# A change to a kernel

A Trainium2 kernel in raw Bass. Each change is traced through the code before it is run; then its result is given, and at the end why.

## The inputs

From the reference program:

~~~python
D_MODEL = 2048
BATCH = 1
SEQ = 256
DEPTH = 1
ATTN_HEADS = 16
ATTN_HEAD_DIM = 128
ATTN_W = ATTN_HEADS * ATTN_HEAD_DIM
SSM_HEADS = 32
SSM_HEAD_DIM = 64
SSM_W = SSM_HEADS * SSM_HEAD_DIM
MIX_W = ATTN_W + SSM_W
SSM_GROUPS = 8
SSM_HEADS_PER_GROUP = SSM_HEADS // SSM_GROUPS
SSM_STATE = 128
CONV_WIDTH = 5
CONV_DIM = SSM_W + 2 * SSM_GROUPS * SSM_STATE
CHUNK = 128
IN_W = 3 * ATTN_W + SSM_W + CONV_DIM + 2 * SSM_HEADS
DILATED_PATTERNS = ((128, 1), (512, 4), (2048, 16))
BLK = 64
NUM_BUCKETS = 32
MAX_DISTANCE = 1024
NEG_INF = -1e30
D_FF = 4 * D_MODEL
EPS = 1e-6
kernel_name = "hybrid_dilated_attn_ssd_block"
_drawn_inputs = setup_inputs
def setup_inputs(seed: int = 0) -> dict:
    key = jax.random.key(seed)
    ks = jax.random.split(key, 20)
    f32 = jnp.float32
    nrm = lambda k, shape, s: jax.random.normal(k, shape, f32) * s
    dt0 = jnp.exp(jax.random.uniform(ks[8], (DEPTH, 2, SSM_HEADS), f32,
                                     math.log(1e-3), math.log(1e-1)))
    return {
        "x": nrm(ks[0], (BATCH, SEQ, D_MODEL), 1.0),
        "norm_mix_g": 1.0 + nrm(ks[1], (DEPTH, D_MODEL), 0.02),
        "w_in": nrm(ks[2], (DEPTH, D_MODEL, IN_W), D_MODEL ** -0.5),
        "q_norm_g": 1.0 + nrm(ks[3], (DEPTH, ATTN_HEAD_DIM), 0.02),
        "k_norm_g": 1.0 + nrm(ks[4], (DEPTH, ATTN_HEAD_DIM), 0.02),
        "rel_bias": nrm(ks[5], (NUM_BUCKETS, ATTN_HEADS), 0.5),
        "conv_w": nrm(ks[6], (DEPTH, CONV_WIDTH, CONV_DIM), CONV_WIDTH ** -0.5),
        "conv_b": nrm(ks[7], (DEPTH, CONV_DIM), 0.01),
        "dt_bias": dt0 + jnp.log(-jnp.expm1(-dt0)),
        "a_log": jnp.log(jax.random.uniform(ks[9], (DEPTH, 2, SSM_HEADS), f32, 1.0, 16.0)),
        "d_skip": 1.0 + nrm(ks[10], (DEPTH, SSM_HEADS), 0.1),
        "ssd_norm_g": 1.0 + nrm(ks[11], (DEPTH, SSM_W), 0.02),
        "w_out": nrm(ks[12], (DEPTH, MIX_W, D_MODEL), MIX_W ** -0.5),
        "norm_mlp_g": 1.0 + nrm(ks[13], (DEPTH, D_MODEL), 0.02),
        "w_up": nrm(ks[14], (DEPTH, D_MODEL, D_FF), D_MODEL ** -0.5),
        "w_down": nrm(ks[15], (DEPTH, D_FF, D_MODEL), D_FF ** -0.5),
    }
def setup_inputs(seed=0):
    import zlib
    import numpy as np
    out = dict(_drawn_inputs(seed))
    spreads = {}
    factors = {'norm_mix_g': 2.921,
     'q_norm_g': 8.0,
     'k_norm_g': 8.0,
     'conv_b': 5.512,
     'ssd_norm_g': 4.533,
     'norm_mlp_g': 3.404}
    for name, (base, spread) in spreads.items():
        noise = np.random.default_rng([zlib.crc32(name.encode()), seed]).standard_normal(out[name].shape)
        drawn = base * np.exp(spread * noise) if base else spread * noise
        out[name] = __import__('jax').numpy.asarray(drawn.astype(out[name].dtype))
    for name, factor in factors.items():
        out[name] = (out[name] * factor).astype(out[name].dtype)
    return out
~~~

## The kernel

This version passes the check below. Parts that the changes do not touch are left out, as marked.

~~~python
import math
from contextlib import ExitStack
import numpy as np
import concourse.bass as bass
from concourse import mybir
P = 128
SEQ, D_MODEL, D_FF = 256, 2048, 8192
HEADS, HEAD_DIM = 16, 128
SSM_HEADS, SSM_DIM, GROUPS = 32, 64, 8
PER_GROUP = SSM_HEADS // GROUPS
CONV_DIM = 4096
TAPS = 5
# ... lines 13 to 38 left out
                         * np.float32(nb - max_exact)).astype(np.int32)
    return (rel > 0) * nb + np.where(n < max_exact, n, np.minimum(large, nb - 1))
def bias_constants():
    rel = np.arange(512) - (SEQ - 1)
    table = np.zeros((BUCKETS + 1, 512), np.float32)
    table[t5_bucket(rel), np.arange(512)] = 1.0
    count = sum(((np.abs(rel) <= window // 2) & (rel % step == 0)).astype(int) for window, step in PATTERNS)
    table[BUCKETS] = np.where(count > 0, np.log(np.maximum(count, 1)), -1e30)
    return table
def build(nc, x, norm_mix_g, w_in, q_norm_g, k_norm_g, rel_bias, conv_w, conv_b, dt_bias, a_log,
          d_skip, ssd_norm_g, w_out, norm_mlp_g, w_up, w_down, bias_table, out):
    f32, f32r = mybir.dt.float32, mybir.dt.float32r
    ALU, ACT, AX = mybir.AluOpType, mybir.ActivationFunctionType, mybir.AxisListType
    ds = bass.ds
    ctx = ExitStack()
    w_in_v = w_in[0].rearrange("(t p) n -> p t n", p=P)
    w_out_v = w_out[0].rearrange("(t p) n -> p t n", p=P)
    w_up_v = w_up[0].rearrange("(t p) n -> p t n", p=P)
    w_down_v = w_down[0].rearrange("(t p) n -> p t n", p=P)
    x_v = x[0].rearrange("(t p) (n c) -> p t n c", p=P, c=UNIT)
    out_v = out[0].rearrange("(t p) (n c) -> p t n c", p=P, c=UNIT)
    rel_rows = nc.dram_tensor("rel_rows", [HEADS, 512], f32).ap()
    rel_tiles = nc.dram_tensor("rel_tiles", [P, HEADS, ROW], f32).ap()
    decay_rows = nc.dram_tensor("decay_rows", [64, SEQ], f32).ap()
    with ctx:
        words = (nc.sbuf_usable_end - nc.sbuf_base - 64) // 32 * 8
        ctx.enter_context(nc.sbuf_tensor("arena", [P, words], f32))
        end = nc.sbuf_base
        top = [end - 4 * words]
        def place(name, shape, dt=f32, at=None):
            size = 4 * int(np.prod(shape[1:]))
            offset = top[0] if at is None else at
            if at is None:
                top[0] += (size + 31) // 32 * 32
                assert top[0] <= end, (name, top[0], end)
            return nc.alloc_sbuf_tensor_at(name, shape, dt, offset=offset)
        act_base = top[0]
        actT_hi = place("actT_hi", [P, KT, SEQ], f32r)
        actT_lo = place("actT_lo", [P, KT, SEQ], f32r)
        xres = place("xres", [P, 4, TT, UNIT], f32, at=act_base)
        cat_base = top[0]
        cat_hi = place("cat_hi", [P, 2 * KT, SEQ], f32r)
        cat_lo = place("cat_lo", [P, 2 * KT, SEQ], f32r)
        hid_hi = place("hid_hi", [P, KT, SEQ], f32r, at=cat_base)
        hid_lo = place("hid_lo", [P, KT, SEQ], f32r, at=cat_base + KT * SEQ * 4)
        raw = [place(f"raw{j}", [P, KC, UNIT]) for j in range(CH)]
        w_hi = [place(f"w_hi{j}", [P, KC, UNIT], f32r) for j in range(RING)]
# ... lines 86 to 91 stand in the diff
        small = place("small", [P, 48])
        halfneg = place("halfneg", [P, 8])
        dskip = place("dskip", [P, 16])
        dskip_all = place("dskip_all", [P, SSM_HEADS])
        tokp = place("tokp", [P, 5, 64])
        phase = top[0]
        x_in = place("x_in", [P, TT, D_MODEL], at=cat_base)
        junk = place("junk", [P, D_MODEL], at=cat_base + 16384)
        rowsA = place("rowsA", [P, P], at=cat_base + 24576)
        rowsB = place("rowsB", [114, P], at=cat_base + 25088)
        relw = place("relw", [BUCKETS + 1, HEADS], at=cat_base + 25600)
        reltab = place("reltab", [BUCKETS + 1, 512], at=cat_base + 25664)
        relout = place("relout", [HEADS, 512], at=cat_base + 27712)
        junk2 = place("junk2", [P, D_MODEL], at=phase + 16384)
        rs_row = place("rs_row", [P, SEQ], at=phase + 24576)
        rs_diag = place("rs_diag", [P, TT, P], at=phase + 25600)
        xg = [place(f"xg{i}", [P, KC, SEQ], at=phase + 2048 * i) for i in range(2)]
        ssd = [cat_base, cat_base + 16384, cat_base + 32768, cat_base + 32768 + 16384]
        def at_of(cursor, size):
            offset = cursor[0]
            cursor[0] += size
            return offset
        lo1 = [cat_base + 32768]
        dt_raw = place("dt_raw", [P, KT, 64], at=at_of(lo1, 4096))
# ... lines 116 to 121 stand in the diff
        xtok = place("xtok", [P, TT, SEQ], at=at_of(lo2, 2048))
        mean_sq = place("mean_sq", [P, SEQ], at=at_of(lo2, 1024))
# ... lines 124 to 129 stand in the diff
        cbm = place("cbm", [P, 6, P], at=at_of(hi1, 3072))
        mix = [place(f"mix{i}", [P, 6, P], at=at_of(hi1, 3072)) for i in range(PER_GROUP)]
        decay = place("decay", [P, 2, PER_GROUP, SEQ], at=at_of(hi1, 8192))
# ... lines 133 to 139 stand in the diff
        lo4 = [cat_base + 32768 + 16384]
        dtv = {n: place("dt_" + n, [64, SEQ], at=at_of(lo4, 1024))
               for n in ("v", "e", "r", "z", "z2", "p", "soft", "a")}
        prefix = place("prefix", [64, TT, P + 1], at=at_of(lo4, 1088))
        dt_rows = place("dt_rows", [64, 5, P], at=at_of(lo4, 2560))
        dtcol = place("dtcol", [64, 8], at=at_of(lo4, 64))
        one_row = place("one_row", [64, P], at=at_of(lo4, 512))
        qk_n = [place(n, [P, TT, UNIT], at=cat_base + 32768 * i + 12288) for i, n in enumerate(("q_n", "k_n"))]
        att = [phase]
        sq_tmp = place("sq_tmp", [P, TT, UNIT], at=at_of(att, 4096))
        v_hi, v_lo = (place(n, [P, TT, UNIT], f32r, at=at_of(att, 4096)) for n in ("v_hi", "v_lo"))
        qkT_hi, qkT_lo = (place(n, [P, 4, 2, SEQ], f32r, at=at_of(att, 8192)) for n in ("qkT_hi", "qkT_lo"))
        bias_t = [place(f"bias_t{i}", [P, ROW], at=at_of(att, 4 * ROW)) for i in range(2)]
        prob = [place(f"prob{i}", [P, TT, SEQ], at=at_of(att, 2048)) for i in range(2)]
        pT_hi, pT_lo = (place(n, [P, TT, SEQ], f32r, at=at_of(att, 2048)) for n in ("pT_hi", "pT_lo"))
        soft = place("soft", [P, 2, 4, TT], at=at_of(att, 64))
        qk_s = small[:, 8:32].rearrange("p (a h) -> p a h", a=3)
        assert att[0] <= end
        mlp = [phase + 4096]
        acc = place("acc", [P, 4, TT, UNIT], at=at_of(mlp, 16384))
        sq_junk = place("sq_junk", [P, UNIT], at=at_of(mlp, 2048))
        relu_t = place("relu_t", [P, 4, SEQ], at=at_of(mlp, 4096))
        relu_sq = place("relu_sq", [P, 4, SEQ], at=at_of(mlp, 4096))
        ssum = place("ssum", [P, TT, 4], at=at_of(mlp, 32))
        inv_ms = place("inv_ms", [P, 3, TT], at=at_of(mlp, 32))
        assert mlp[0] <= end
        psum = ctx.enter_context(nc.psum_tensor("psum", [P, 8, UNIT], f32))
        M0, M1 = psum[:, 6, :], psum[:, 7, :]
        def bank_pair(n):
            return psum[:, 2 * n:2 * n + 2, :]
        def tiles(n):
            return bank_pair(n).rearrange("p b (t s) -> p (b t) s", t=2)
        def sem(name):
            return ctx.enter_context(nc.semaphore(name))
# ... lines 174 to 180 stand in the diff
        x_sq, x_sq_dve, x_ms, x_rs, rs_diagonal, rs_spread, rs_row_in = (sem(n) for n in (
            "x_sq", "x_sq_dve", "x_ms", "x_rs", "rs_diagonal", "rs_spread", "rs_row_in"))
        params_t, params_ready, rel_done, rel_copied, rel_stored = (sem(n) for n in (
            "params_t", "params_ready", "rel_done", "rel_copied", "rel_stored"))
        xt_done, xg_ready, xh_ready, xl_ready = (sem(n) for n in ("xt_done", "xg_ready", "xh_ready", "xl_ready"))
        dt_hi_ready, dt_lo_ready, dt_done, dt_act, dt_step, dt_tok, decay_stored = (sem(n) for n in (
            "dt_hi_ready", "dt_lo_ready", "dt_done", "dt_act", "dt_step", "dt_tok", "decay_stored"))
        m0_free, m1_free = sem("m0_free"), sem("m1_free")
        xbc_in, conv_step, conv_tanh, xbc_ready = (sem(n) for n in (
            "xbc_in", "conv_step", "conv_tanh", "xbc_ready"))
        decay_in = sem("decay_in")
        args_ready, decays_ready, scaled, mix_ready, y_done = (sem(n) for n in (
            "args_ready", "decays_ready", "scaled", "mix_ready", "y_done"))
        x_transposed, xtok_ready, cb_done, cb_masked = (sem(n) for n in (
            "x_transposed", "xtok_ready", "cb_done", "cb_masked"))
        gated, gate_squared, norm_summed, ln_ready, rn_ready, newton_step, normed, ssd_hi, ssd_lo = (sem(n) for n in (
            "gated", "gate_squared", "norm_summed", "ln_ready", "rn_ready", "newton_step", "normed", "ssd_hi", "ssd_lo"))
        z_tanh, z_ready = sem("z_tanh"), sem("z_ready")
        qk_sq, qk_ss, qk_ms, qk_rs, qk_normed, v_high, v_low = (sem(n) for n in (
            "qk_sq", "qk_ss", "qk_ms", "qk_rs", "qk_normed", "v_high", "v_low"))
        bias_in = [sem(f"bias_in{i}") for i in range(2)]
        qk_transposed, qkT_ready, scores, logits, neg_max, probs, recip, p_normed = (sem(n) for n in (
            "qk_transposed", "qkT_ready", "scores", "logits", "neg_max", "probs", "recip", "p_normed"))
        qkT_high, pT_high = sem("qkT_high"), sem("pT_high")
        p_transposed, pT_ready, pv_done, att_hi, att_lo = (sem(n) for n in (
            "p_transposed", "pT_ready", "pv_done", "att_hi", "att_lo"))
        xres_in, added, squared_mid, mid_step = sem("xres_in"), sem("added"), sem("squared_mid"), sem("mid_step")
        relu_done, relu_squared, hid_hi_s, hid_lo_s, down_added, out_stored = (sem(n) for n in (
            "relu_done", "relu_squared", "hid_hi_s", "hid_lo_s", "down_added", "out_stored"))
        block = ctx.enter_context(nc.Block())
        def positive(count):
            return not isinstance(count, int) or count > 0
        def wait_low(eng, U, j):
            if j in DVE_CHUNKS:
                eng.wait_ge(lo_dve, len(DVE_CHUNKS) * U + DVE_CHUNKS.index(j) + 1)
            else:
                eng.wait_ge(lo_pool, len(POOL_CHUNKS) * U + POOL_CHUNKS.index(j) + 1)
        MIX_UNITS = 24
        OUT_U = MIX_UNITS
        MLP_U = OUT_U + 8
        @block.sync
        def _(sp):
            def load(U, j, pieces):
                if positive(U):
                    wait_low(sp, U - 1, j)
                at = 0
                for src in pieces:
# ... lines 228 to 319 left out
        def _(pool):
            pool.memset(ident[:, :], 1.0).then_inc(consts, 1)
            pool.memset(ones[:, :], 1.0).then_inc(consts, 1)
# ... lines 323 to 327 left out
            pool.memset(conv_in[:, :, :, SEQ + 2:SEQ + 4], 0.0).then_inc(consts, 1)
            pool.memset(dtcol[:, 3:4], 1.0).then_inc(consts, 1)
            pool.memset(mask[:, :, :], 1.0).then_inc(consts, 1)
            pool.wait_ge(consts, 10)
            pool.memset(dtcol[0:32, 3:4], -1.0).then_inc(consts, 1)
            pool.wait_ge(consts, 11)
            pool.affine_select(out=ident[:, :], in_=ident[:, :], compare_op=ALU.is_equal, fill=0.0, base=0,
                               pattern=[[-1, P]], channel_multiplier=1).then_inc(pool_masks, 1)
            for i in (0, 2):
                pool.affine_select(out=mask[:, i, :], in_=mask[:, i, :], compare_op=ALU.is_ge, fill=0.0, base=0,
                                   pattern=[[1, P]], channel_multiplier=-1).then_inc(pool_masks, 1)
            for i in (3, 5):
                pool.affine_select(out=mask[:, i, :], in_=mask[:, i, :], compare_op=ALU.is_ge, fill=0.0, base=0,
                                   pattern=[[-1, P]], channel_multiplier=1).then_inc(pool_masks, 1)
            pool.wait_ge(x_ms, 1)
            pool.tensor_tensor(small[:, 4:6], small[:, 2:4], halfneg[:, 0:2], ALU.pow).then_inc(x_rs, 1)
            def low(U, j):
                i = j % RING
                pool.wait_ge(hi_ready, CH * U + j + 1)
                pool.tensor_tensor(w_lo[i][:, :, :], raw[j][:, :, :], w_hi[i][:, :, :].bitcast(f32),
                                   ALU.subtract).then_inc(lo_pool, 1)
            def unit(U):
                for j in POOL_CHUNKS:
                    low(U, j)
            def qk_root(n):
                pool.wait_ge(qk_ms, n + 1)
                pool.tensor_tensor(qk_s[:, 2, :], qk_s[:, 1, :], halfneg[:, :], ALU.pow).then_inc(qk_rs, 1)
            def att_window(a):
                for s in range(WIN):
                    r, j = divmod(s, CH)
                    if j in POOL_CHUNKS:
                        low(12 + 3 * a + r, j)
                    if s == 11 + LEAD:
                        qk_root(2 * a)
                    if s == 19 + LEAD:
                        qk_root(2 * a + 1)
            for U in range(3):
                unit(U)
            with pool.Fori(3, 12) as U:
                unit(U)
            att_window(0)
            with pool.Fori(1, 4) as a:
                att_window(a)
            with pool.Fori(OUT_U, MLP_U + 32) as U:
                unit(U)
        @block.scalar
        def _(act):
# ... lines 375 to 380 stand in the diff
            act.wait_ge(table_in, 1)
            act.wait_ge(x_in_s[0], 16)
            act.activation(junk[:, :], x_in[:, 0, :], ACT.Square, accum_out=small[:, 0:1]).then_inc(x_sq, 1)
            act.wait_ge(x_in_s[1], 16)
            act.wait_ge(x_sq, 1)
            act.activation(junk[:, X_SPLIT:], x_in[:, 1, X_SPLIT:], ACT.Square, accum_out=small[:, 44:45]).then_inc(x_sq, 1)
            def x_high(R):
                r = R % 8
                act.wait_ge(xg_ready, R + 1)
                act.activation(actT_hi[:, KC * r:KC * r + KC, :], xg[R % 2][:, :, :], ACT.Copy).then_inc(xh_ready, 1)
            def high(U, j):
                act.wait_ge(raw_in[j], 48 * (U + 1))
                if positive(CH * U + j - RING + 1):
                    act.wait_ge(chunk_used, CH * U + j - RING + 1)
                act.activation(w_hi[j % RING][:, :, :], raw[j][:, :, :], ACT.Copy).then_inc(hi_ready, 1)
            def high_ahead(U0, s):
                n, j = divmod(s + LEAD, CH)
                high(U0 + n, j)
            def xbc_copy(G, i):
                act.wait_ge(chunk_used, 24 * G_pair(G, i) + CH * (i + 1))
                if not isinstance(G, int) or G > 1:
                    act.wait_ge(conv_step, 20 * (G - 1))
                act.wait_ge(consts, 8)
                act.activation(conv_in[:, i, :, 2:2 + SEQ], tiles(i), ACT.Copy).then_inc(xbc_in, 1)
            def G_pair(G, i):
                return (G - i) // 2 if isinstance(G, int) else pair_of[0]
            pair_of = [None]
            def z_tanh_of(m):
                act.wait_ge(chunk_used, 24 * (m + 1))
                act.wait_ge(gated, 2 * m + 1)
                act.activation(zs[:, :, :], tiles(2), ACT.Tanh, scale=0.5).then_inc(z_tanh, 1)
            def head_exp(H, h):
                act.wait_ge(args_ready, H + 1)
                act.activation(mix[h][:, :, :], mix[h][:, :, :], ACT.Exp).then_inc(decays_ready, 1)
            def conv_tanh_of(G):
                act.wait_ge(conv_step, 20 * (G + 1))
                act.activation(conv_t[:, :, :], conv[:, :, :], ACT.Tanh).then_inc(conv_tanh, 1)
            def ssd_slot(s, m, more=True):
                for i, o in enumerate(GROUP_SLOT):
                    G, k = 2 * m + i, s - o
                    if k in (0, 1):
                        for h in (2 * k, 2 * k + 1):
                            head_exp(4 * G + h, h)
                    if k == 2:
                        act.wait_ge(x_transposed, G + 1)
                        act.activation(xtok[:, :, :], M0.rearrange("p (t s) -> p t s", t=2), ACT.Copy)\
                            .then_inc(xtok_ready, 1)
# ... lines 428 to 433 stand in the diff
                        act.wait_ge(m1_free, G + 2)
                        act.activation(log_ms[:, :], mean_sq[:, :], ACT.Ln).then_inc(ln_ready, 1)
                        act.wait_ge(ln_ready, G + 1)
                        act.activation(rnorm[:, :], log_ms[:, :], ACT.Exp, scale=-0.5).then_inc(rn_ready, 1)
                    if k == 11:
                        act.wait_ge(normed, G + 1)
                        for c in range(2):
                            ins = act.activation(cat_hi[:, ds(KT + 2 * G + c, 1), :], gate_n[:, c:c + 1, :], ACT.Copy,
                                                 scale=parB[:, ds(96 + 2 * G + c, 1)])
                        ins.then_inc(ssd_hi, 1)
            def qk_square(n, a):
                i = n_parity[0]
                act.wait_ge(chunk_used, 24 * (4 + a) + CH * (i + 1))
                if positive(n):
                    act.wait_ge(qk_ss, n)
                act.activation(sq_tmp[:, :, :], bank_pair(i), ACT.Square).then_inc(qk_sq, 1)
            n_parity = [0]
            def v_copy(a):
                act.wait_ge(chunk_used, 24 * (5 + a))
                act.wait_ge(att_lo, 4 * a + 1)
                act.activation(v_hi[:, :, :], bank_pair(2), ACT.Copy).then_inc(v_high, 1)
            def att_slot(s, g):
                for h in range(4):
                    H = 4 * g + h
                    if s == h + 1:
                        act.wait_ge(qk_transposed, H + 1)
                        act.activation(qkT_hi[:, h, 0, :], (M0, M1)[h % 2][:, 0:SEQ], ACT.Copy, scale=gqk[:, 0:1])
                        act.activation(qkT_hi[:, h, 1, :], (M0, M1)[h % 2][:, SEQ:2 * SEQ], ACT.Copy)\
                            .then_inc(qkT_high, 1)
                    if s == 6 + 4 * h:
                        act.wait_ge(neg_max, H + 1)
                        for t in range(TT):
                            ins = act.activation(prob[h % 2][:, t, :], prob[h % 2][:, t, :], ACT.Exp,
                                                 bias=soft[:, h % 2, 1, t:t + 1], accum_out=soft[:, h % 2, 2, t:t + 1])
                        ins.then_inc(probs, 1)
                    if s == 8 + 4 * h:
                        act.wait_ge(p_transposed, H + 1)
                        act.activation(pT_hi[:, :, :], M1.rearrange("p (t s) -> p t s", t=2), ACT.Copy)\
                            .then_inc(pT_high, 1)
                    if s == 10 + 4 * h:
                        act.wait_ge(pv_done, H + 1)
                        act.activation(cat_hi[:, ds(H, 1), :], M1[:, 0:SEQ].rearrange("p (o s) -> p o s", o=1),
                                       ACT.Copy).then_inc(att_hi, 1)
            high(0, 0)
            act.wait_ge(rs_spread, 1)
            act.activation(rs_row[:, :], bank_pair(2)[:, 0, 0:SEQ], ACT.Copy).then_inc(rs_row_in, 1)
            high(0, 1)
# ... lines 481 to 487 left out
            act.activation(dt_hi[:, :, :], dt_raw[:, :, :], ACT.Copy).then_inc(dt_hi_ready, 1)
# ... lines 489 to 579 left out
            def hid_high(n, q):
                act.wait_ge(relu_squared, 4 * q + n + 1)
                act.activation(hid_hi[:, 4 * n:4 * n + 4, :], relu_sq[:, :, :], ACT.Copy).then_inc(hid_hi_s, 1)
# ... lines 583 to 594 left out
        def _(dve):
            tt_, ts_, stt_ = dve.tensor_tensor, dve.tensor_scalar, dve.scalar_tensor_tensor
# ... lines 597 to 605 left out
            tt_(small[:, 1:2], small[:, 1:2], small[:, 44:45], ALU.add).then_inc(x_sq_dve, 1)
# ... lines 607 to 615 left out
            def x_gain_root(R):
# ... lines 617 to 621 left out
                for k in range(KC):
                    ins = stt_(xg[R % 2][:, k, :], (M0, M1)[R % 2][:, SEQ * k:SEQ * (k + 1)],
                               parB[:, 64 + KC * R + k:65 + KC * R + k], rs_row[:, :], ALU.mult, ALU.mult)
                ins.then_inc(xg_ready, 1)
            def x_gain(R, g0):
# ... lines 627 to 634 left out
                tt_(xg[R % 2][:, :, :], (M0, M1)[R % 2].rearrange("p (t s) -> p t s", t=KC), gain, ALU.mult)\
                    .then_inc(xg_ready, 1)
            def x_low(R):
                r = R % 8
                dve.wait_ge(xh_ready, R + 1)
                tt_(actT_lo[:, KC * r:KC * r + KC, :], xg[R % 2][:, :, :],
                    actT_hi[:, KC * r:KC * r + KC, :].bitcast(f32), ALU.subtract).then_inc(xl_ready, 1)
            def low(U, j):
                i = j % RING
                dve.wait_ge(hi_ready, CH * U + j + 1)
                tt_(w_lo[i][:, :, :], raw[j][:, :, :], w_hi[i][:, :, :].bitcast(f32), ALU.subtract).then_inc(lo_dve, 1)
# ... lines 646 to 658 left out
            def mix_head(G, h):
# ... lines 660 to 667 left out
                tt_(w[:, 0:6:5, :], w[:, 0:3:2, :], w[:, 3:6:2, :], ALU.add).then_inc(mix_ready, 1)
# ... lines 669 to 686 left out
            def mask_cb(G):
                dve.wait_ge(cb_done, G + 1)
                cb = M1.rearrange("p (t l) -> p t l", l=P)
                for k0, k1, b in ((0, 2, 0), (2, 3, 3), (3, 4, 0), (4, 6, 2)):
                    ins = tt_(cbm[:, k0:k1, :], cb[:, b:b + k1 - k0, :], mask[:, k0:k1, :], ALU.mult)
                ins.then_inc(cb_masked, 1)
            def gate_group(G, i):
                dve.wait_ge(y_done, 4 * G + 8)
                for c in range(2):
                    ins = stt_(gate_t[:, c, :], xbc[:, c, :], dskip[:, ds(2 * G + c, 1)],
                               M0[:, SEQ * c:SEQ * (c + 1)], ALU.mult, ALU.add)
                ins.then_inc(m0_free, 1)
                dve.wait_ge(m0_free, G + 2)
                dve.wait_ge(z_ready, pair_of[0] + 1)
                tt_(gate[:, :, :], gate_t[:, :, :], zs[:, 2 * i:2 * i + 2, :], ALU.mult).then_inc(gated, 1)
            pair_of = [None]
            def group_mean(G):
                dve.wait_ge(norm_summed, G + 1)
                ts_(mean_sq[:, :], M1[:, 0:SEQ], 1.0 / (4 * 256), EPS, ALU.mult, ALU.add).then_inc(m1_free, 1)
            def group_norm(G):
                dve.wait_ge(rn_ready, G + 1)
                stt_(newton[:, :], rnorm[:, :], -0.5, rnorm[:, :], ALU.mult, ALU.mult).then_inc(newton_step, 1)
                dve.wait_ge(newton_step, 3 * G + 1)
                dve.wait_ge(m1_free, G + 2)
                tt_(newton[:, :], newton[:, :], mean_sq[:, :], ALU.mult).then_inc(newton_step, 1)
                dve.wait_ge(newton_step, 3 * G + 2)
                stt_(rnorm[:, :], newton[:, :], 1.5, rnorm[:, :], ALU.add, ALU.mult).then_inc(newton_step, 1)
                dve.wait_ge(newton_step, 3 * G + 3)
                rb = rnorm[:, :].rearrange("p (o s) -> p o s", o=1).broadcast_to([P, 2, SEQ])
                tt_(gate_n[:, :, :], gate[:, :, :], rb, ALU.mult).then_inc(normed, 1)
            def group_low(G):
                dve.wait_ge(normed, G + 1)
                dve.wait_ge(ssd_hi, G + 1)
                for c in range(2):
                    k = ds(KT + 2 * G + c, 1)
                    ins = stt_(cat_lo[:, k, :], gate_n[:, c:c + 1, :], parB[:, ds(96 + 2 * G + c, 1)],
                               cat_hi[:, k, :].bitcast(f32), ALU.mult, ALU.subtract)
                ins.then_inc(ssd_lo, 1)
            def z_silu(m):
                dve.wait_ge(z_tanh, m + 1)
                stt_(zs[:, :, :], zs[:, :, :], 1.0, tiles(2), ALU.add, ALU.mult).then_inc(z_ready, 1)
            def next_group(G, k):
                if k == 9:
                    silu(G)
                if 8 <= k < 12:
                    decay_args(G, k - 8)
            def ssd_slot(s, m, more=True):
                pair_of[0] = m
                for i, o in enumerate(GROUP_SLOT):
                    G, k = 2 * m + i, s - o
                    if k == 2:
                        mask_cb(G)
                    if 2 <= k < 6:
# ... lines 740 to 745 stand in the diff
                        group_norm(G)
                    if k == 11:
                        group_low(G)
                    if k in CONV_SLOTS and (i == 0 or more):
                        convolve(G + 1, 1 - i, CONV_SLOTS[k])
                    if i == 0 or more:
                        next_group(G + 1, k)
                if s == 2:
                    z_silu(m)
            def qk_sum(n):
                dve.wait_ge(qk_sq, n + 1)
                sq = sq_tmp[:, :, :].rearrange("p t (h e) -> p (t h) e", e=HEAD_DIM)
                dve.tensor_reduce(qk_s[:, 0, :], sq, axis=AX.X, op=ALU.add).then_inc(qk_ss, 1)
                dve.wait_ge(qk_ss, n + 1)
                ts_(qk_s[:, 1, :], qk_s[:, 0, :], 1.0 / HEAD_DIM, EPS, ALU.mult, ALU.add).then_inc(qk_ms, 1)
            def qk_norm(n, i, a):
                dve.wait_ge(qk_rs, n + 1)
                if positive(4 * a):
                    dve.wait_ge(qk_transposed, 4 * a)
                rs = qk_s[:, 2, :].rearrange("p (h o) -> p h o", o=1).broadcast_to([P, 8, HEAD_DIM])
                tt_(qk_n[i][:, :, :].rearrange("p t (h e) -> p (t h) e", e=HEAD_DIM),
                    bank_pair(i).rearrange("p t (h e) -> p (t h) e", e=HEAD_DIM), rs, ALU.mult).then_inc(qk_normed, 1)
            def att_slot(s, g):
                if s == 2:
                    dve.wait_ge(v_high, g + 1)
                    tt_(v_lo[:, :, :], bank_pair(2), v_hi[:, :, :].bitcast(f32), ALU.subtract).then_inc(v_low, 1)
                for h in range(4):
                    H = 4 * g + h
                    i = h % 2
                    if s == h + 1:
                        dve.wait_ge(qkT_high, H + 1)
                        stt_(qkT_lo[:, h, 0, :], (M0, M1)[i][:, 0:SEQ], gqk[:, 0:1],
                             qkT_hi[:, h, 0, :].bitcast(f32), ALU.mult, ALU.subtract)
                        tt_(qkT_lo[:, h, 1, :], (M0, M1)[i][:, SEQ:2 * SEQ], qkT_hi[:, h, 1, :].bitcast(f32),
                            ALU.subtract).then_inc(qkT_ready, 1)
                    if s == 5 + 4 * h:
                        dve.wait_ge(scores, H + 1)
                        dve.wait_ge(bias_in[i], 16 * (2 * g + h // 2 + 1))
                        dve.memset(small[:, 40:41], 0.0)
                        for t in range(TT):
                            ins = dve.tensor_tensor_reduce(
                                out=prob[i][:, t, :], in0=M0[:, SEQ * t:SEQ * (t + 1)],
                                in1=bias_t[i][:, P * (1 - t):P * (1 - t) + SEQ], scale=1.0, scalar=-3e38,
                                op0=ALU.add, op1=ALU.max, accum_out=soft[:, i, 0, t:t + 1])
                        ins.then_inc(logits, 1)
                        dve.wait_ge(logits, H + 3)
                        ts_(soft[:, i, 1, :], soft[:, i, 0, :], -1.0, None, ALU.mult).then_inc(neg_max, 1)
# ... lines 793 to 799 left out
                    if s == 8 + 4 * h:
                        dve.wait_ge(pT_high, H + 1)
                        tt_(pT_lo[:, :, :], M1.rearrange("p (t s) -> p t s", t=2), pT_hi[:, :, :].bitcast(f32),
                            ALU.subtract).then_inc(pT_ready, 1)
                    if s == 10 + 4 * h:
                        dve.wait_ge(att_hi, H + 1)
                        tt_(cat_lo[:, ds(H, 1), :], M1[:, 0:SEQ].rearrange("p (o s) -> p o s", o=1),
                            cat_hi[:, ds(H, 1), :].bitcast(f32), ALU.subtract).then_inc(att_lo, 1)
# ... lines 808 to 828 left out
            dve.tensor_copy(relout[:, :], M1[0:HEADS, :]).then_inc(rel_copied, 1)
            dve.wait_ge(dt_hi_ready, 1)
            tt_(dt_lo[:, :, :], dt_raw[:, :, :], dt_hi[:, :, :].bitcast(f32), ALU.subtract).then_inc(dt_lo_ready, 1)
# ... lines 832 to 839 left out
            def dt_softplus():
# ... lines 841 to 847 left out
                then_step(tt_(z, e, r, ALU.mult))
                then_step(tt_(z2, z, z, ALU.mult))
# ... lines 850 to 856 left out
            def dt_sums():
# ... lines 858 to 866 left out
                then_step(ts_(dt_rows[B, 2, :], prefix[B, 1, 0:P], -1.0, prefix[B, 0, P:P + 1], ALU.mult, ALU.subtract))
            def dt_tokens():
                dve.wait_ge(dt_tok, 1)
                dve.tensor_copy(tokp[:, :, :].rearrange("p a h -> p (a h)"), M1[:, 0:320]).then_inc(m1_free, 1)
# ... lines 871 to 907 left out
            def out_add(n):
                dve.wait_ge(chunk_used, CH * (OUT_U + n + 1))
                dve.wait_ge(xres_in, 32)
                if n < 4:
                    tt_(xres[:, n], bank_pair((0, 1, 2, 0)[n]), xres[:, n], ALU.add).then_inc(added, 1)
                else:
                    tt_(acc[:, n - 4], bank_pair((1, 2, 0, 1)[n - 4]), xres[:, n - 4], ALU.add).then_inc(added, 1)
# ... lines 915 to 938 left out
            def relu_square(n, q):
# ... lines 940 to 944 left out
                tt_(relu_sq[:, :, :], relu_t[:, :, :], relu_t[:, :, :], ALU.mult).then_inc(relu_squared, 1)
            def hid_low(n, q):
                dve.wait_ge(hid_hi_s, 4 * q + n + 1)
                tt_(hid_lo[:, 4 * n:4 * n + 4, :], relu_sq[:, :, :], hid_hi[:, 4 * n:4 * n + 4, :].bitcast(f32),
                    ALU.subtract).then_inc(hid_lo_s, 1)
# ... lines 950 to 973 left out
        def _(pe):
            def mm(o, lhsT, rhs, first, last, **kw):
                return pe.matmul(o, lhsT, rhs, start=first, stop=last, **kw)
            pe.sem_inc(y_done, PER_GROUP)
            def chunk_by_weights(U, j, pair, skip=False):
# ... lines 979 to 981 left out
                for kk in range(KC):
                    k = KC * j + kk
                    for c in range(4):
                        cols = slice(P * c, P * c + P)
                        for n, (w, a) in enumerate(((w_hi, actT_lo), (w_lo, actT_hi), (w_hi, actT_hi))):
                            ins = mm(res[:, c, :], w[i][:, kk, cols], a[:, k, :],
                                     k == 0 and n == 0 and c % 2 == 0,
                                     k == KT - 1 and n == 2, skip_group_check=True)
                ins.then_inc(chunk_used, 1)
            def chunk_by_tokens(U, j, pair, hi, lo, k0):
                wait_low(pe, U, j)
                i = j % RING
                for kk in range(KC):
                    k = KC * j + kk
                    for t in range(TT):
                        toks = slice(P * t, P * t + P)
                        for n, (a, w) in enumerate(((lo, w_hi), (hi, w_lo), (hi, w_hi))):
                            ins = mm(bank_pair(pair)[:, t, :], a[:, k0 + k, toks], w[i][:, kk, :],
                                     k == 0 and n == 0, k == KT - 1 and n == 2)
                ins.then_inc(chunk_used, 1)
            def rows_round(R):
                r = R % 8
                bank = (M0, M1)[R % 2]
                if positive(R - 1):
                    pe.wait_ge(xg_ready, R - 1)
                for kk in range(KC):
                    for t in range(TT):
                        k = KC * r + kk
                        src = (x_in[:, t, P * k:P * k + P] if R < 8 else
                               acc[:, k // 4, t, P * (k % 4):P * (k % 4) + P])
                        ins = pe.transpose(bank[:, SEQ * kk + P * t:SEQ * kk + P * t + P], src, ident[:, :])
                ins.then_inc(xt_done, 1)
            def ssd_slot(s, m):
                for i, o in enumerate(GROUP_SLOT):
                    G, k = 2 * m + i, s - o
                    if k == 1:
                        pe.wait_ge(xbc_ready, G + 1)
                        pe.wait_ge(m0_free, G + 1)
                        for t in range(TT):
                            for c in range(2):
                                ins = pe.transpose(M0[:, SEQ * t + P * c:SEQ * t + P * c + P],
                                                   xbc[:, c, P * t:P * t + P], ident[:, :])
                        ins.then_inc(x_transposed, 1)
                        pe.wait_ge(m1_free, G + 1)
                        for t in range(TT):
                            ins = mm(M1[:, SEQ * t:SEQ * (t + 1)], xbc[:, 2, P * t:P * t + P], xbc[:, 3, :], True, True)
                        ins.then_inc(cb_done, 1)
                    if k in (5, 7):
                        pe.wait_ge(xtok_ready, G + 1)
                        pe.wait_ge(mix_ready, 4 * G + k - 3)
                        for t in range(TT):
                            for h in (k - 5, k - 4):
                                ins = mm(M0[64 * (h % 2):64 * (h % 2) + 64, SEQ * (h // 2):SEQ * (h // 2 + 1)],
                                         xtok[:, t, 64 * h:64 * h + 64], mix[h][:, 4 * t:4 * t + 2, :],
                                         t == 0, t == TT - 1)
# ... lines 1037 to 1046 stand in the diff
                    H = 4 * g + h
                    if s == h:
                        pe.wait_ge(qk_normed, 2 * g + 2)
                        if h == 0:
                            pe.wait_ge(m0_free, 9)
                            pe.wait_ge(logits, 4 * g + 2)
                        if h == 1:
                            pe.wait_ge(m1_free, 9)
                            pe.wait_ge(att_lo, 4 * g + 1)
                        if h > 1:
                            pe.wait_ge(qkT_ready, H - 1)
                        for n in range(2):
                            for t in range(TT):
                                ins = pe.transpose((M0, M1)[h % 2][:, SEQ * n + P * t:SEQ * n + P * t + P],
                                                   qk_n[n][:, t, P * h:P * h + P], ident[:, :])
                        ins.then_inc(qk_transposed, 1)
                    if s == 4 + 4 * h:
                        pe.wait_ge(qkT_ready, 4 * g + max(h + 1, 3))
                        if h > 0:
                            pe.wait_ge(logits, H + 2)
                        for t in range(TT):
                            for n, (q, k) in enumerate(((qkT_lo, qkT_hi), (qkT_hi, qkT_lo), (qkT_hi, qkT_hi))):
                                ins = mm(M0[:, SEQ * t:SEQ * (t + 1)], q[:, h, 0, P * t:P * t + P], k[:, h, 1, :],
                                         n == 0, n == 2)
                        ins.then_inc(scores, 1)
                    if s == 7 + 4 * h:
                        pe.wait_ge(p_normed, H + 1)
                        if h == 0:
                            pe.wait_ge(qkT_ready, 4 * g + 4)
                        else:
                            pe.wait_ge(att_lo, H + 1)
                        for n in range(TT):
                            for t in range(TT):
                                ins = pe.transpose(M1[:, SEQ * n + P * t:SEQ * n + P * t + P],
                                                   prob[h % 2][:, t, P * n:P * n + P], ident[:, :])
                        ins.then_inc(p_transposed, 1)
                    if s == 9 + 4 * h:
                        pe.wait_ge(pT_ready, H + 1)
                        pe.wait_ge(v_low, g + 1)
                        for t in range(TT):
                            for n, (v, p) in enumerate(((v_lo, pT_hi), (v_hi, pT_lo), (v_hi, pT_hi))):
                                ins = mm(M1[:, 0:SEQ], v[:, t, P * h:P * h + P], p[:, t, :],
                                         t == 0 and n == 0, t == TT - 1 and n == 2)
                        ins.then_inc(pv_done, 1)
            pe.wait_ge(pool_masks, 1)
            pe.wait_ge(consts, 11)
            pe.wait_ge(rows_in, 128)
# ... lines 1094 to 1096 left out
            for R in range(3):
# ... lines 1098 to 1101 left out
                if R == 0:
                    pe.wait_ge(consts, 2)
                    pe.wait_ge(rs_diagonal, 2)
                    for t in range(TT):
                        ins = mm(bank_pair(2)[:, 0, P * t:P * (t + 1)], ones[:, :], rs_diag[:, t, :], True, True)
                    ins.then_inc(rs_spread, 1)
            def dt_unit():
                pe.wait_ge(xg_ready, 8)
                pe.wait_ge(dt_lo_ready, 1)
                for k in range(KT):
                    for n, (w, a) in enumerate(((dt_hi, actT_lo), (dt_lo, actT_hi), (dt_hi, actT_hi))):
                        ins = mm(M0[0:64, 0:SEQ], w[:, k, :], a[:, k, :], k == 0 and n == 0, k == KT - 1 and n == 2)
                ins.then_inc(dt_done, 1)
            for s in range(WIN):
# ... lines 1116 to 1121 left out
                if s == 5:
                    pe.wait_ge(relw_in, 32)
                    pe.wait_ge(xg_ready, 8)
                    mm(M1[0:HEADS, :], relw[:, :], reltab[:, :], True, True).then_inc(rel_done, 1)
                if s == 6:
                    dt_unit()
                if s == 12:
                    pe.wait_ge(rel_copied, 1)
                    pe.wait_ge(dt_step, DT_STEPS)
                    for i in range(5):
                        ins = pe.transpose(M1[:, 64 * i:64 * i + 64], dt_rows[:, i, :], ident[0:64, 0:64])
# ... lines 1133 to 1233 left out
~~~

## The check

Each version is built for the chip and then run in the instruction-level simulator with its race detector on. The run must end, and the outputs must be finite and agree with the reference within bounds. A version can fail by a data race, a semaphore race, a deadlock, NaN or inf, wrong values, a read of memory that it has not written, or a refusal by the build. The simulator fills memory that was never written with NaN and refuses most reads of bytes that still belong to an earlier tile.

## Change 1, to the kernel above

~~~diff
--- before.py
+++ after.py
@@ -86,6 +86,7 @@
         w_lo = [place(f"w_lo{j}", [P, KC, UNIT], f32r) for j in range(RING)]
         ident = place("ident", [P, P])
         ones = place("ones", [P, P])
+        ones_r = place("ones_r", [P, P], f32r)
         parA = place("parA", [P, P])
         parB = place("parB", [P, 114])
         gqk = place("gqk", [P, 1])
@@ -116,6 +117,7 @@
         dt_hi = place("dt_hi", [P, KT, 64], f32r, at=at_of(lo1, 4096))
         dt_lo = place("dt_lo", [P, KT, 64], f32r, at=at_of(lo1, 4096))
         lo2 = [cat_base + 32768]
+        lo3 = [cat_base]
         gate_t = place("gate_t", [P, 2, SEQ], at=at_of(lo2, 2048))
         gate = place("gate", [P, 2, SEQ], at=at_of(lo2, 2048))
         gate_sq = place("gate_sq", [P, 2, SEQ], at=at_of(lo2, 2048))
@@ -124,6 +126,7 @@
         log_ms = place("log_ms", [P, SEQ], at=at_of(lo2, 1024))
         rnorm = place("rnorm", [P, SEQ], at=at_of(lo2, 1024))
         newton = place("newton", [P, SEQ], at=at_of(lo2, 1024))
+        sq_hi, sq_lo = (place(n, [P, 2, SEQ], f32r, at=at_of(lo3, 2048)) for n in ("sq_hi", "sq_lo"))
         gate_n = gate_t
         hi1 = [phase + 4096]
         mask = place("mask", [P, 6, P], at=at_of(hi1, 3072))
@@ -133,7 +136,6 @@
         zs = place("zs", [P, 4, SEQ], at=at_of(hi1, 4096))
         conv_in = place("conv_in", [P, 2, 4, SEQ + 4], at=at_of(hi1, 8320))
         assert hi1[0] <= end, (hi1[0], end)
-        lo3 = [cat_base]
         conv = place("conv", [P, 4, SEQ], at=at_of(lo3, 4096))
         conv_t = place("conv_t", [P, 4, SEQ], at=at_of(lo3, 4096))
         xbc = place("xbc", [P, 4, SEQ], at=at_of(lo3, 4096))
@@ -174,7 +176,7 @@
         raw_in = [sem(f"raw_in{j}") for j in range(CH)]
         hi_ready, lo_pool, lo_dve, chunk_used = sem("hi_ready"), sem("lo_pool"), sem("lo_dve"), sem("chunk_used")
         x_in_s = [sem(f"x_in{t}") for t in range(TT)]
-        table_in = sem("table_in")
+        table_in, ones_rounded, sq_high, sq_low = (sem(n) for n in ("table_in", "ones_rounded", "sq_high", "sq_low"))
         rows_in, relw_in, col_in, dtw_in, dskip_in = (sem(n) for n in (
             "rows_in", "relw_in", "col_in", "dtw_in", "dskip_in"))
         consts, pool_masks = sem("consts"), sem("pool_masks")
@@ -375,6 +377,7 @@
             act.dma_start(x_in[:, 1, :].rearrange("p (n c) -> p n c", c=UNIT), x_v[:, 1]).then_inc(x_in_s[1], 16)
             act.wait_ge(consts, 2)
             act.activation(junk[:, 0:1], ones[:, 0:1], ACT.Square).then_inc(table_in, 1)
+            act.activation(ones_r[:, :], ones[:, :], ACT.Copy).then_inc(ones_rounded, 1)
             act.dma_start(reltab[:, :], bias_table).then_inc(relw_in, 16)
             act.wait_ge(consts, 4)
             act.dma_start(relw[0:BUCKETS, :], rel_bias).then_inc(relw_in, 16)
@@ -428,6 +431,8 @@
                     if k == 8:
                         act.wait_ge(gated, G + 2)
                         act.activation(gate_sq[:, :, :], gate[:, :, :], ACT.Square).then_inc(gate_squared, 1)
+                        act.wait_ge(gate_squared, G + 1)
+                        act.activation(sq_hi[:, :, :], gate_sq[:, :, :], ACT.Copy).then_inc(sq_high, 1)
                     if k == 8 and (i == 0 or more):
                         conv_tanh_of(G + 1)
                     if k == 10:
@@ -740,6 +745,10 @@
                         mix_head(G, k - 2)
                     if k == 8:
                         gate_group(G, i)
+                    if k == 8:
+                        dve.wait_ge(sq_high, G + 1)
+                        tt_(sq_lo[:, :, :], gate_sq[:, :, :], sq_hi[:, :, :].bitcast(f32), ALU.subtract)\
+                            .then_inc(sq_low, 1)
                     if k == 9:
                         group_mean(G)
                     if k == 10:
@@ -1037,10 +1046,12 @@
                                 if t == TT - 1:
                                     ins.then_inc(y_done, 1)
                     if k == 9:
-                        pe.wait_ge(gate_squared, G + 1)
+                        pe.wait_ge(sq_low, G + 1)
+                        pe.wait_ge(ones_rounded, 1)
                         pe.wait_ge(cb_masked, G + 1)
                         for c in range(2):
-                            ins = mm(M1[:, 0:SEQ], ones[:, :], gate_sq[:, c, :], c == 0, c == 1)
+                            mm(M1[:, 0:SEQ], ones_r[:, :], sq_lo[:, c, :], c == 0, False)
+                            ins = mm(M1[:, 0:SEQ], ones_r[:, :], sq_hi[:, c, :], False, c == 1)
                         ins.then_inc(norm_summed, 1)
             def att_slot(s, g):
                 for h in range(4):
~~~

### Trace

1. The hunks in order.
   - `ones_r`, a new f32r tile of 512 bytes per partition, is placed after `ones`, so every later `place`, and `phase`, moves up 512 bytes.
   - `lo3 = [cat_base]` moves up.
   - `sq_hi` and `sq_lo`, f32r, 2048 bytes each, take the first `lo3` bytes.
   - The old `lo3` line goes, so `conv`, `conv_t` and `xbc` are placed behind them.
   - Semaphores `ones_rounded`, `sq_high` and `sq_low` are added.
   - ACT rounds `ones` into `ones_r`.
   - ACT at k == 8 writes `sq_hi`.
   - DVE at k == 8 writes `sq_lo`.
   - PE at k == 9 does four f32r matmuls into M1 instead of two f32 ones.

2. Space. KT = 16, KC = 2 (a 512-column bank holds KC pieces of 256) and CH = 8. `actT` takes 32768 bytes, `cat` 65536 and `raw` 32768, in all 131072. The rings take 8192·RING. The constants are 512·4 + 480 + 32 + 192 + 32 + 64 + 128 + 1280 = 4256 with `ones_r`. The largest phase layout is `hi1`: 4096 + 3072 + 3072 + 12288 + 8192 + 4096 + 8320 = 43136. With RING = 4 the total is 211232. The Trainium skill gives about 208 KiB usable, 212992 bytes; less 64 this leaves about 1.7 KB before `sbuf_base`. RING and the base are not printed, but RING = 5 would not have fitted before either. No refusal follows from this.

3. `ones_r`. ACT writes it after `act.wait_ge(consts, 2)`, the same gate as the existing read of `ones`. PE reads it after `pe.wait_ge(ones_rounded, 1)`. It has its own bytes. Closed.

4. The square split. For G = 0, ACT waits for `gated` 2, writes `gate_sq`, waits for `gate_squared` 1, writes `sq_hi` and raises `sq_high` to 1. DVE waits for `sq_high` 1, which implies `gate_sq` is written, and raises `sq_low` to 1. PE waits for `sq_low` 1, so both halves are complete. For G = 7 the thresholds are 8. Could ACT overwrite `sq_hi` while PE reads it? ACT at k == 10 waits for `m1_free` G + 2, raised by `group_mean` after `norm_summed` G + 1; PE is done by then. The same wait covers the DVE read of `gate_sq`, since `norm_summed` follows `sq_low`. DVE's own next `sq_lo` write comes after `group_mean`'s wait. Closed.

5. Deadlock at k == 8? DVE runs `gate_group` first, which raises `gated`, and only then waits for `sq_high`. ACT needs only `gated` and its own square before `sq_hi`, and `conv_tanh_of` stands after it. No cycle.

6. Matmul flags. c = 0: `sq_lo` starts, `sq_hi` accumulates; c = 1: both accumulate and the last stops. Four matmuls write the same 256 columns of M1. Both operands are f32r and are written as f32r by ACT or DVE. The high and low parts sum to the square almost exactly. Legal and accurate.

7. The moved layout, relative to `cat_base`. Before: `conv` 0–4096, `conv_t` 4096–8192, `xbc` 8192–12288. After: `sq_hi` 0–2048, `sq_lo` 2048–4096, `conv` 4096–8192, `conv_t` 8192–12288, `xbc` 12288–16384. `cat_hi` tiles are 1024 bytes; SSD outputs go to tile KT + 2G + c, from 16384 upward, so they are not touched. `x_in` covers 0–16384 and already covered the old places of these tiles.

8. Who else uses 12288–16384? `qk_n = [place(n, [P, TT, UNIT], at=cat_base + 32768 * i + 12288) ...]` gives `q_n` at 12288 with 2·512·4 = 4096 bytes, that is 12288–16384. It is now exactly `xbc`. Formerly it began where `xbc` ended. `k_n` begins at 32768 + 12288, where `lo2` ends (6144 + 2048 + 4096 = 12288). Are `q_n` and `xbc` live together?

9. Timing. Pair m takes three units, since `z_tanh_of` waits for `chunk_used` 24(m+1). The z data is consumed at s == 2 of the following window. Thus pair m = 3, groups 6 and 7, is processed while units 12–14 stream, which is attention window 0. `qk_square(0, 0)` waits for `chunk_used` 24·4 + 8 = 104, the end of unit 12, slot 7 of that window. Pool runs `qk_root(0)` at `s == 11 + LEAD` and `qk_root(1)` at `s == 19 + LEAD`, against PE slots of about 11 and 19.

10. Where are groups 6 and 7 at that time? Each group needs k = 0 to 11, and the single `xbc` is rewritten by `silu(G + 1)` at k == 9, after `gate_group(G)` reads it at k == 8. Two groups in a 24-slot window therefore sit about 12 slots apart (`GROUP_SLOT` itself is not printed). Group 6 has gate at 8 and silu for 7 at 9. Group 7 has PE reads of `xbc` at about 13 and `gate_group(7)` at about 20. So `xbc` of group 7 is live in slots 9 to 20.

11. Could `qk_norm(0, 0, 0)` come after slot 20? Its call is in a left-out line. It reads `qk_s[:, 2, :]`, and `qk_root(1)` overwrites that row after waiting only for `qk_ms` 2. So norm 0 must precede `qk_sum(1)` on DVE for the passing code to be safe. `qk_root(1)` stands at about slot 19, and pool's later chunks wait behind it. Hence norm 0 belongs between roughly 11 and 19, inside the live range of `xbc`.

12. Is anything ordering it? `qk_norm` waits for `qk_rs` 1, reached through `qk_ms`, `qk_ss`, `qk_sq` and `chunk_used` 104. For a = 0 the `qk_transposed` wait is skipped by `positive(4 * a)`. None of these covers PE's later reads at group 7's k == 1: `pe.transpose(... xbc[:, c, P * t:P * t + P] ...)` and the `xbc[:, 2]`, `xbc[:, 3]` matmul. PE there waits for `xbc_ready` 8, `m0_free` 8 and `m1_free` 8, raised by silu and by group 6's work, not by `qk_normed`. With the norm at slots 12 or 13, close behind its root, the DVE write and the PE reads of the same bytes have no order. If the norm is issued after `mask_cb(7)`, the wait for `cb_done` 8 orders PE's reads before it. Then `gate_group(7)` takes the bytes of normalized q as its skip input. If it preceded silu, silu would destroy `q_n`.

13. Remaining places. `sq_hi` and `sq_lo` share bytes 0–4096 with `cat_hi` heads 0–3. Head 0 is written after `pv_done`, and PE's attention work on M1 waits for `m1_free` 9, past group 7's sum. `conv` and `conv_t` end before 12288 and do not meet `q_n`.

14. Weighing. The split arithmetic and its semaphores are sound. The fault is that `xbc` has slid onto `q_n` while both are in use in attention window 0. The detector should meet an unordered DVE write against PE reads of `xbc` first. A read of `xbc` bytes that `q_n` has overwritten is the second possibility, if the hidden slot of `qk_norm` falls after `mask_cb(7)`. The forecast is a data race.

Verdict before the run: it fails with a data race (chance of passing: 4 in 100).

### Result

The version failed with a data race.

~~~text
RaceCondition: Single-core race (core 0)
WRITE(q_n_132) without proper synchronization with prior op READ(xbc_119) which is PE instruction #2689, but this WRITE is only synchronized with PE instructions through #2664.
Prior Instruction I-7767 :  PE Matmult wait:S[m0_free]>=8 out=[dt.float32@psum_set+3072:[[4096, 128], [1, 128]]] in=[dt.float32@ident_72_set:[[128, 128], [1, 128]], dt.float32@xbc_119_set:[[1024, 128], [1, 128]]] start_tensor_calc=True stop_tensor_calc=True is_transpose=True tile_size=(128, 128) tile_position=(0, 0) 
Current Instruction I-5380 : DVE TensorTensor wait:S[qk_rs]>=1 out=[dt.float32@q_n_132_set:[[1024, 128], [1, 1024]]] in=[dt.float32@psum_set:[[4096, 128], [1, 1024]], dt.float32@small_78_set+24:[[48, 128], [1, 8], [0, 128]]] op=AluOpType.mult  update:S[qk_normed]++1
~~~

## Trying a fix

Steps 8 and 12 found it: PE #2689, waiting for `m0_free` 8, transposes `xbc_119` while DVE, past `qk_rs` 1 but synchronized only through #2664, writes `q_n_132`. `xbc` must return to 8192–12288; the split can reuse the bytes of `mean_sq` through `newton`, idle at k == 8.

~~~diff
--- before.py
+++ after.py
@@ -127,5 +127,6 @@
         rnorm = place("rnorm", [P, SEQ], at=at_of(lo2, 1024))
         newton = place("newton", [P, SEQ], at=at_of(lo2, 1024))
-        sq_hi, sq_lo = (place(n, [P, 2, SEQ], f32r, at=at_of(lo3, 2048)) for n in ("sq_hi", "sq_lo"))
+        sq_hi, sq_lo = (place(n, [P, 2, SEQ], f32r, at=cat_base + 40960 + 2048 * i)
+                        for i, n in enumerate(("sq_hi", "sq_lo")))
         gate_n = gate_t
         hi1 = [phase + 4096]
~~~

`xbc` again ends where `q_n` begins, and no space is added. The split fills 40960–45056, ending where `k_n` begins. The new risk is reuse: `normed` G closes the previous group's reads, `norm_summed` G + 1 precedes `mean_sq`, and `m1_free` G + 2 precedes `log_ms` and `rnorm`. For group 0, `y_done` follows PE's reads of `dt_lo`. A fault the first race hid remains possible, but the order looks complete. Chance of passing: 89 in 100.

The patched version passed the check.

The run confirms the patched placement; it was not made on a chip. The patch cures the fault: `xbc` and `q_n` no longer share bytes. No wait is added and the whole split is kept. What it gives up is separate storage: `sq_hi` now lies on `mean_sq` and `log_ms`, `sq_lo` on `rnorm` and `newton`, so those tiles depend on the existing waits.

## Why change 1 failed

The rule is the message's: a write must be synchronized with the earlier read of the same bytes. In the passing kernel only disjoint bytes protected this pair.

A chip would be harmed (not run). The read needs `xbc_ready` 8, so the write follows `silu(7)`. It is not ordered after that read, so it precedes `mask_cb(7)`'s wait on `cb_done`. VectorE's queue is FIFO by the Trainium skill, so `gate_group(7)` then reads normalized q as `xbc`.

The trace in hindsight. The forecast was right. Step 8 decided it by adding up the bytes, and step 12 found the missing order.

Step 4 is false in "For G = 7 the thresholds are 8": that holds for `gate_squared`, `sq_high` and `sq_low`, but `act.wait_ge(gated, G + 2)` asks for 9. Nothing depends on it. Step 1 is false in "every later `place`": tiles given an offset from `cat_base` stay where they were with respect to `ones_r`, since `cat_base` is taken before it. Step 7 counts from `cat_base`, so it is not affected.

Steps 9 to 11 inferred slots from `GROUP_SLOT`, `LEAD` and a `qk_norm` call that are left out. The message settles step 12's alternatives: the write comes after `silu(7)` and without the order that `cb_done` 8 would give. In the patched version `xbc` ends at 12288 again, which bears out step 8.

To carry over. When a buffer is inserted ahead of others on a shared placement cursor, recompute the byte range of each buffer behind it and compare them with every other tile over the same region, whether placed at a fixed offset or by another cursor, then look for what orders their users.
